# A change to a kernel

A Trainium2 kernel in raw Bass for eight cores. Each change is traced through the code before it is run; then its result is given, and at the end why.

## The inputs

From the reference program:

~~~python
D_MODEL = 1024
BATCH = 8
SEQ = 2048
DEPTH = 1
DEC_BATCH = 128
DEC_SEQ = 8
D_CONV = 512
CONV_WIDTH = 31
HG_HEADS = 4
HG_DK = 128
HG_DV = 128
D_HGRN = HG_HEADS * HG_DK
MEM_HEADS = 4
MEM_HEAD_DIM = 128
D_MEM = MEM_HEADS * MEM_HEAD_DIM
N_MEM = 256
N_BRANCH = 3
D_FF = -(-(8 * D_MODEL) // (3 * 256)) * 256
CHUNK = 32
EPS = 1e-6
D_IN = 2 * D_CONV + 4 * D_HGRN + D_MEM + N_BRANCH * D_MODEL
def setup_inputs(seed: int = 0) -> dict:
    key = jax.random.key(seed)
    ks = iter(jax.random.split(key, 32))
    def nrm(shape, scale):
        return jax.random.normal(next(ks), shape, jnp.float32) * scale
    def gain(shape):
        return 1.0 + nrm(shape, 0.02)
    return {
        'x_prompt': nrm((BATCH, SEQ, D_MODEL), 1.0),
        'x_sample': nrm((DEC_BATCH, DEC_SEQ, D_MODEL), 1.0),
        'mem_prompt': nrm((BATCH, N_MEM, D_MODEL), 1.0),
        'state_conv': nrm((DEPTH, DEC_BATCH, CONV_WIDTH - 1, D_CONV), 0.5),
        'state_hgrn': nrm((DEPTH, DEC_BATCH, HG_HEADS, HG_DK, HG_DV), 0.3),
        'cache_mem_k': nrm((DEPTH, DEC_BATCH, N_MEM, MEM_HEADS, MEM_HEAD_DIM), 1.0),
        'cache_mem_v': nrm((DEPTH, DEC_BATCH, N_MEM, MEM_HEADS, MEM_HEAD_DIM), 1.0),
        'norm_pre_mix': gain((DEPTH, D_MODEL)),
        'norm_post_mix': gain((DEPTH, D_MODEL)),
        'norm_pre_ffn': gain((DEPTH, D_MODEL)),
        'norm_post_ffn': gain((DEPTH, D_MODEL)),
        'w_in': nrm((DEPTH, D_MODEL, D_IN), D_MODEL ** -0.5),
        'conv_w': nrm((DEPTH, CONV_WIDTH, D_CONV), CONV_WIDTH ** -0.5),
        'conv_b': nrm((DEPTH, D_CONV), 0.02),
        'conv_ln_g': gain((DEPTH, D_CONV)),
        'conv_ln_b': nrm((DEPTH, D_CONV), 0.02),
        'w_conv_out': nrm((DEPTH, D_CONV, D_MODEL), D_CONV ** -0.5),
        'hg_lb_logits': nrm((DEPTH + 1, D_HGRN), 0.5),
        'hg_norm_g': gain((DEPTH, HG_DV)),
        'w_hg_out': nrm((DEPTH, D_HGRN, D_MODEL), D_HGRN ** -0.5),
        'mem_norm_g': gain((DEPTH, D_MODEL)),
        'w_mem_kv': nrm((DEPTH, D_MODEL, 2 * D_MEM), D_MODEL ** -0.5),
        'w_mem_out': nrm((DEPTH, D_MEM, D_MODEL), D_MEM ** -0.5),
        'w_out': nrm((DEPTH, D_MODEL, D_MODEL), D_MODEL ** -0.5),
        'w_ffn_gate': nrm((DEPTH, D_MODEL, D_FF), D_MODEL ** -0.5),
        'w_ffn_up': nrm((DEPTH, D_MODEL, D_FF), D_MODEL ** -0.5),
        'w_ffn_down': nrm((DEPTH, D_FF, D_MODEL), D_FF ** -0.5),
    }
~~~

## The kernel

This version passes the check below. Parts that the changes do not touch are left out, as marked.

~~~python
from contextlib import ExitStack
import numpy as np
import ml_dtypes
import concourse.bass as bass
import concourse.mybir as mybir
from concourse.bass_utils import run_bass_kernel_spmd
F32 = mybir.dt.float32
BF16 = mybir.dt.bfloat16
AF = mybir.ActivationFunctionType
ALU = mybir.AluOpType
AX = mybir.AxisListType
EPS = 1e-6
# ... lines 13 to 23 left out
    def up(self, *ev):
        self.n += self.step
        self.seen[(self.name,) + ev] = self.n
        return self.sem, self.step
    def at(self, *ev):
        return self.sem, (self.known[(self.name,) + ev] if self.known else self.step)
class Group:
    def __init__(self, gi, name, kind, tiles):
        self.gi, self.name, self.kind, self.tiles = gi, name, kind, tiles
        self.W = 128 * len(tiles)
GROUPS = [Group(g, "p%d" % g, "p", list(range(4 * g, 4 * g + 4))) for g in range(4)] + [Group(4, "s", "s", [16])]
SG = GROUPS[4]
def build_program(known):
# ... lines 37 to 39 left out
        return nc.dram_tensor(name, list(shape), dt, kind="ExternalInput").ap()
    def dout(name, shape, dt=F32):
        return nc.dram_tensor(name, list(shape), dt, kind="ExternalOutput").ap()
    def dint(name, shape, dt=BF16):
        return nc.dram_tensor(name, list(shape), dt, kind="Internal").ap()
# ... lines 45 to 51 left out
    w1 = {nm: din("w1" + nm, [128, 8, 512]) for nm in W1_COLS}
# ... lines 53 to 78 left out
    with st:
# ... lines 80 to 93 left out
        lbt = sb("lbt", [128, 4, 4], F32)
# ... lines 95 to 97 left out
        Vbp = sb("Vbp", [128, 2, 512], BF16)
# ... lines 99 to 102 left out
        decs = sb("decs", [128, 4, 16], F32)
        dpre = sb("dpre", [128, 16, 3], F32)
        dsuf = sb("dsuf", [128, 16, 3], F32)
        dtile = sb("dtile", [128, 4, 4], F32)
        Q = [st.enter_context(nc.psum_tensor("Q%d" % i, [128, 1024], F32)) for i in range(4)]
        def bank(b):
            return Q[b // 2][:, 512 * (b % 2):512 * (b % 2) + 512]
# ... lines 110 to 120 left out
        def W(nm):
            return rb(W1[nm] * KB, 8, 512)
# ... lines 123 to 132 left out
        def Kp(G, h):
            return page(1, G, h)
# ... lines 135 to 138 left out
        Kpall = rf(116 * KB, 2048).rearrange("p (n c i) -> p n c i", n=16, c=4)
        KV = rb(132 * KB, 16, 544)
        KV4 = KV.rearrange("p n (b i) -> p n b i", i=32)
# ... lines 142 to 151 left out
        kinvs, kends = rb(114 * KB, 4, 128), rb(115 * KB, 4, 128)
# ... lines 153 to 155 left out
        qdall = rb(149 * KB, 2048).rearrange("p (n c i) -> p n c i", n=16, c=4)
        qtall = rb(153 * KB, 2048).rearrange("p (n c i) -> p n c i", n=16, c=4)
        qt = rb(153 * KB, 4, 512)
        def ogT(G):
            return rb(153 * KB, 4, G.W)
        def vb(tt):
            return rb(157 * KB + KB * tt, 512)
# ... lines 163 to 193 left out
        wmk, wmv, memT = rb(73 * KB, 8, 512), rb(100 * KB, 8, 512), rb(81 * KB, 8, 256)
        gMem = rf(173 * KB, 1024)
        def kvp(i):
            return rf((173, 175, 177, 85)[i] * KB, 512)
# ... lines 198 to 242 left out
        w1_in = {nm: counter("w1_" + nm, 16) for nm in W1}
        bf_done = {nm: counter("bf_" + nm, 16) for nm in ("mix", "cache", "ffn")}
        x_in = [counter("x_in%d" % i, 16) for i in range(6)]
        kv_out = counter("kv_out", 16)
        hT_out = counter("hT_out", 16)
        br_out = [counter("br_out%d" % i, 16) for i in range(3)]
# ... lines 249 to 268 left out
        proj_done = counter("proj_done")
# ... lines 270 to 280 left out
        mem_ready = counter("mem_ready")
        act_step = counter("act_step")
# ... lines 283 to 285 left out
        v_ready = counter("v_ready")
# ... lines 287 to 301 left out
        setup_dve = counter("setup_dve")
        dve_step = counter("dve_step")
# ... lines 304 to 307 left out
        qd_ready = counter("qd_ready")
        kw_ready = counter("kw_ready")
# ... lines 310 to 320 left out
        vb_ready = counter("vb_ready")
# ... lines 322 to 325 left out
        kinv_ready = counter("kinv_ready")
        dtab_ready = counter("dtab_ready")
# ... lines 328 to 337 left out
        for i_, n_ in enumerate((0, 1, 2, 3, "m0", "m1")):
# ... lines 339 to 343 left out
        x_slot = {2: 2, 3: 3, "m0": 4, "m1": 5}
# ... lines 345 to 350 left out
        def before(n):
            order = [0, 1, 2, 3, "m0", "m1"] + list(range(4, 17))
# ... lines 353 to 356 left out
        def tensor_program(pe):
# ... lines 358 to 361 left out
            def mm(out, pairs, start=True, stop=True):
                ins = None
                n = len(pairs)
                for i, (a, b) in enumerate(pairs):
                    ins = pe.matmul(out, lhsT=a, rhs=b, start=(start and i == 0), stop=(stop and i == n - 1))
                return ins
            def norm_T(n):
                pe.wait_ge(*h_ready.at(n))
                b = hbank(n)
                take(b)
                pb = bank(b).bitcast(BF16)
                for k in range(8):
                    ins = pe.transpose(pb[:, 128 * k:128 * k + 128], hbv(n)[:, 128 * k:128 * k + 128], identb[:])
                ins.then_inc(*tr_done.up("h", n))
                held[b] = hT_ready.at(n)
# ... lines 377 to 382 left out
            def memory_kv():
                pe.wait_ge(*wkv_in.at(1, 3))
                pe.wait_ge(*hT_ready.at("m1"))
                for mt in range(2):
                    for e, wv in ((0, wmk), (1, wmv)):
                        b = (4, 5, 6, 3)[2 * mt + e]
                        take(b)
                        mm(bank(b), [(memT[:, k, 128 * mt:128 * mt + 128], wv[:, k, :]) for k in range(8)]).then_inc(*proj_done.up("kv", mt, e))
                        held[b] = mem_ready.at("kv", mt, e)
                for m in range(2):
                    take(4 + m)
                    for h in (2 * m, 2 * m + 1):
                        ins = mm(bank(4 + m)[:, 256 * (h % 2):256 * (h % 2) + 256], [(wmk[:, k, 128 * h:128 * h + 128], memT[:, k, :]) for k in range(8)])
                    ins.then_inc(*proj_done.up("kT", m))
                    held[4 + m] = mem_ready.at("kT", m)
            for n in GROUPS[0].tiles:
                norm_T(n)
            ring = [0, 1, 2, 7]
            turn = [0]
            def next_bank():
                b = ring[turn[0] % 4]
                turn[0] += 1
                take(b)
                return b
            def stage_proj(G):
                hT, Wg = hTv(G), G.W
                pe.wait_ge(*hT_ready.at(G.tiles[-1]))
                def feat(nm, h):
                    return [(W(nm)[:, k, 128 * h:128 * h + 128], hT[:, k, :]) for k in range(8)]
# ... lines 412 to 428 stand in the diff
                    held[b] = act_step.at(G.name, "thf", h)
                    b = next_bank()
# ... lines 431 to 442 stand in the diff
                for j in range(4):
                    b = next_bank()
                    mm(bank(b)[:, 0:Wg], feat("cb", j)).then_inc(*proj_done.up(G.name, "cb", j))
                    held[b] = th_ready.at(G.name, j)
                    b = next_bank()
                    mm(bank(b)[:, 0:Wg], feat("ca", j)).then_inc(*proj_done.up(G.name, "ca", j))
                    held[b] = u_ready.at(G.name, j)
                if G.gi >= 3:
                    b = next_bank()
                    mm(bank(b), tok("cb", len(G.tiles) - 1)).then_inc(*proj_done.up(G.name, "cb", "ut"))
                    held[b] = th_ready.at(G.name, "ut")
                    b = next_bank()
                    mm(bank(b), tok("ca", len(G.tiles) - 1)).then_inc(*proj_done.up(G.name, "ca", "ut"))
                    held[b] = u_ready.at(G.name, "ut")
                if G.gi == 0:
                    memory_kv()
                    pe.wait_ge(*w1_in["hgt"].at(3))
                for tt in range(len(G.tiles)):
                    b = next_bank()
                    mm(bank(b), tok("hgt", tt)).then_inc(*proj_done.up(G.name, "hgt", tt))
                    held[b] = hgt_ready.at(G.name, tt)
            def conv_part(G, J, bs, lo, hi):
# ... lines 465 to 470 left out
                for k in range(lo, hi):
                    for i in range(2):
                        for c in range(2):
                            j, rows, cols = 2 * J + c, slice(64 * i, 64 * i + 64), slice(64 * c, 64 * c + 64)
                            if G.kind == "p":
# ... lines 476 to 483 left out
            def ln_sums(G):
                pe.wait_ge(*conv_evac.at(G.name, 3))
                take(4)
                mm(bank(4)[:, 0:G.W], [(ones32[:], LF(G, j)) for j in range(4)])
                take(5)
                if G.kind == "p":
                    pe.wait_ge(*csq_ready.at(G.name))
                mm(bank(5)[:, 0:G.W], [(ones32[:], LK(G, j)) for j in range(3 if G.kind == "p" else 4)]).then_inc(*sums_done.up(G.name))
                held[4] = dve_step.at(G.name, "var")
                held[5] = dve_step.at(G.name, "var")
# ... lines 494 to 501 left out
            def stage_tiles(G):
# ... lines 503 to 520 left out
                def att_av(u):
# ... lines 522 to 524 left out
                    for e in range(2):
                        h = 2 * e2 + e
                        ins = mm(bank(2)[:, 128 * e:128 * e + 128],
                                 [(Vbp[:, mt, 128 * h:128 * h + 128], pT(u % 2)[:, 128 * (2 * e + mt):128 * (2 * e + mt) + 128]) for mt in range(2)])
# ... lines 529 to 531 left out
                for tt in range(4):
                    lo = 128 * tt
                    tap = 16 * (tt % 2)
                    pe.wait_ge(*kw_ready.at(G.name, "k4"))
# ... lines 536 to 541 left out
                    pe.wait_ge(*kw_ready.at(G.name, "all"))
# ... lines 543 to 552 left out
                    pe.wait_ge(*v_ready.at(G.name, 3))
                    take(6)
                    if G.gi == 0 and tt == 0:
                        pe.wait_ge(*setup_dve.at("Sbf"))
# ... lines 557 to 691 left out
            for G in GROUPS:
                Pv = GROUPS[G.gi - 1] if G.gi else None
                pe.wait_ge(*hT2_in[G.gi % 2].at(G.gi))
                for d in range(8):
                    for br in range(3):
# ... lines 697 to 702 left out
                        mm(bank(n % 2)[:, 0:G.W], [(wg2(d, br, k), hT2(G)[:, k, :]) for k in range(8)]
                           ).then_inc(*proj_done.up(G.name, "g", n))
                        held[n % 2] = th_ready.at(G.name, "g", n)
                        take(2 + n % 2)
                        mm(bank(2 + n % 2)[:, 0:G.W], [(wbo(d, br, j), br2(G, br)[:, j, :]) for j in range(4)]
                           ).then_inc(*proj_done.up(G.name, "p", n))
# ... lines 709 to 713 left out
                    if G.kind == "s" and d % 2 and d >= 3:
# ... lines 715 to 719 left out
            def down(G, tt):
                ti = G.tiles[tt]
                for hf in range(2):
# ... lines 723 to 728 left out
                    held[b] = dve_step.at("ffn", ti)
                ins.then_inc(*down_done.up(ti))
            for G in GROUPS:
                pe.wait_ge(*h2T_in[G.gi % 2].at(G.gi))
                for j in range(22):
# ... lines 734 to 738 left out
                    mm(bank(b)[:, 0:G.W], [(wfg(i)[:, k, po:po + 128], h2T(G)[:, k, :]) for k in range(8)]).then_inc(*proj_done.up(G.name, "fg", j))
                    held[b] = sg_ready.at(G.name, j)
                    take(b + 1)
                    mm(bank(b + 1)[:, 0:G.W], [(wfu(i)[:, k, po:po + 128], h2T(G)[:, k, :]) for k in range(8)]).then_inc(*proj_done.up(G.name, "fu", j))
# ... lines 743 to 749 left out
        def scalar_program(act):
# ... lines 751 to 759 left out
            def norm_evac(n, dst):
                act.wait_ge(*tr_done.at("h", n))
                act.copy(dst, bank(hbank(n)).bitcast(BF16).rearrange("p (k t) -> p k t", k=8)).then_inc(*hT_ready.up(n))
            def group_evac(G, tt):
                norm_evac(G.tiles[tt], hTv(G)[:, :, 128 * tt:128 * tt + 128])
# ... lines 765 to 767 left out
            act.copy(vecT[:].rearrange("p j k -> p (j k)"), bank(0)[:, 0:144]).then_inc(*setup_act.up("vec"))
# ... lines 769 to 772 left out
            norm_sq("m0")
            group_evac(GROUPS[0], 2)
            norm_sq("m1")
            group_evac(GROUPS[0], 3)
            act.wait_ge(*setup_dve.at("l"))
# ... lines 778 to 780 left out
            def next_bank():
                b = ring[turn[0] % 4]
                turn[0] += 1
                return bank(b)
            def ln_silu(G, j):
                act.wait_ge(*ln_ready.at(G.name, j))
                act.activation(out=(cTp if G.kind == "p" else cTs)[:, j, :], in_=LF(G, j), func=AF.Silu, scale=vecT[:, j, 32:33], bias=vecT[:, j, 33:34]
                               ).then_inc(*cT_ready.up(G.name, j))
            def ln_root(G):
                act.wait_ge(*dve_step.at(G.name, "var"))
                act.wait_ge(*setup_pool.at("one"))
                act.activation(out=ln_var(G), in_=ln_var(G), func=AF.Sqrt, bias=powc[:, 1:2]).then_inc(*root_ready.up(G.name))
            def stage_proj(G):
                Wg = G.W
                Pv = GROUPS[G.gi - 1] if G.gi else None
                def key_windows(h):
                    if h == 3 and G.kind == "p":
                        act.wait_ge(*qd_ready.at(G.name, 3))
                        if Pv:
                            act.wait_ge(*br_out[1].at(Pv.gi))
                        act.copy(qtall[:, :, 0, :], qdall[:, :, 0, :])
                    act.wait_ge(*kinv_ready.at(G.name, h))
                    if G.kind == "p":
# ... lines 804 to 814 stand in the diff
                    act.wait_ge(*act_step.at(G.name, "thf", h))
                    act.activation(out=Kp(G, h), in_=Fp(G, h), func=AF.Identity, scale=lbt[:, 3, h:h + 1], bias=lbt[:, 2, h:h + 1]).then_inc(*act_step.up(G.name, "k", h))
                    act.activation(out=Fp(G, h), in_=Fp(G, h), func=AF.Identity, scale=lbt[:, 2, h:h + 1], bias=lbt[:, 1, h:h + 1]).then_inc(*f_ready.up(G.name, h))
                    act.wait_ge(*proj_done.at(G.name, "q", h))
# ... lines 819 to 833 stand in the diff
                        act.wait_ge(*u_ready.at(G.name, j - 2))
                    act.activation(out=thp(j % 2)[:, 0:Wg], in_=next_bank()[:, 0:Wg], func=AF.Tanh, scale=0.5).then_inc(*th_ready.up(G.name, j))
# ... lines 836 to 843 stand in the diff
                    if G.kind == "s":
                        act.wait_ge(*conv_out.at("p"))
                    act.activation(out=thp(0), in_=next_bank(), func=AF.Tanh, scale=0.5).then_inc(*th_ready.up(G.name, "ut"))
                    next_bank()
                if G.gi == 0:
                    for mt in range(2):
                        for e in range(2):
                            act.wait_ge(*proj_done.at("kv", mt, e))
                            act.copy(kvp(2 * mt + e), bank((4, 5, 6, 3)[2 * mt + e])).then_inc(*mem_ready.up("kv", mt, e))
# ... lines 853 to 867 stand in the diff
                    act.activation(out=LF(G, j), in_=bank(b), func=AF.Identity, scale=0.5, bias=vecT[:, j, 31:32]).then_inc(*conv_evac.up(G.name, j))
                else:
                    act.activation(out=LF(G, j), in_=bank(b)[:, 0:G.W], func=AF.Identity, scale=0.5, bias=vecT[:, j, 31:32])
                    act.activation(out=LK(G, j), in_=bank(b)[:, 0:G.W], func=AF.Square, scale=0.5, bias=vecT[:, j, 31:32]).then_inc(*conv_evac.up(G.name, j))
            def o_squares(G, tt):
                if G.kind == "p":
                    act.wait_ge(*o_done.at(G.name, tt))
                else:
                    act.wait_ge(*tr_done.at("o", "s"))
# ... lines 877 to 881 left out
            def og_evac(G, tt):
                act.wait_ge(*tr_done.at("og", G.name, tt))
                act.copy(ogT(G)[:, :, 128 * tt:128 * tt + 128], bank(4).bitcast(BF16)[:, 0:512].rearrange("p (h t) -> p h t", h=4)).then_inc(*ogT_ready.up(G.name, tt))
            def stage_tiles(G):
# ... lines 886 to 897 left out
                def pT_evac(u):
# ... lines 899 to 901 left out
                    act.copy(pT(u % 2), bank(2).bitcast(BF16)[:, 0:512]).then_inc(*pT_ready.up(G.name, u))
                def av_evac(u):
                    tt, e2 = divmod(u, 2)
                    act.wait_ge(*mix_done.at(G.name, u))
                    act.copy(omT(G)[:, 2 * e2:2 * e2 + 2, 128 * tt:128 * tt + 128], bank(2)[:, 0:256].rearrange("p (h t) -> p h t", h=2)).then_inc(*om_ready.up(G.name, u))
                def kT_evac(tt):
# ... lines 908 to 910 left out
                    act.copy(kT, bank(3).bitcast(BF16)[:, 0:512]).then_inc(*kT_ready.up(G.name, tt))
                if nt:
                    norm_sq(nt[0])
                if G.gi == 0:
                    act.wait_ge(*kv_out.at("all"))
                    act.wait_ge(*vb_ready.at(1))
# ... lines 917 to 937 left out
            def stage_sample(G):
# ... lines 939 to 941 left out
                act.wait_ge(*kw_ready.at("s", "all"))
# ... lines 943 to 951 left out
                def state_bf(bq):
# ... lines 953 to 955 left out
                    act.copy(S0b[bq % 2].rearrange("p s v -> p (s v)"), S0f[bq].rearrange("p s v -> p (s v)")).then_inc(*s0b_ready.up(bq))
# ... lines 957 to 964 left out
                def pT_evac(q_):
# ... lines 966 to 968 left out
                    act.copy(pT(q_ % 2)[:, 0:256], bank(2).bitcast(BF16)[:, 0:256]).then_inc(*pT_ready.up("s", q_))
# ... lines 970 to 976 left out
                act.wait_ge(*conv_out.at("all"))
# ... lines 978 to 989 left out
                act.copy(omT(G).rearrange("p h t -> p (h t)"), bank(3)).then_inc(*om_ready.up("s", 0))
# ... lines 991 to 1013 left out
            for G in GROUPS:
                Pv = GROUPS[G.gi - 1] if G.gi else None
                for d in range(8):
                    for br in range(3):
                        n = 3 * d + br
                        act.wait_ge(*proj_done.at(G.name, "g", n))
# ... lines 1020 to 1048 left out
            for G in GROUPS:
                for j in range(22):
# ... lines 1051 to 1053 left out
                    act.wait_ge(*proj_done.at(G.name, "fg", j))
# ... lines 1055 to 1067 left out
        def vector_program(dve):
            def own(*ev):
                return dve_step.up(*ev)
            def norm_h(n, gain):
                dve.wait_ge(*rstd_ready.at(n))
                if n in (2, 3, "m0", "m1"):
                    dve.wait_ge(*tr_done.at("h", {2: 0, 3: 1, "m0": 2, "m1": "m0"}[n]))
                dve.scalar_tensor_tensor(hbv(n), xt(x_slot[n]), nst(nst_of[n])[1], gain, op0=ALU.mult, op1=ALU.mult).then_inc(*h_ready.up(n))
            dve.memset(ones32[:], 1.0).then_inc(*setup_dve.up("ones"))
            dve.memset(startp[:], 0.0).then_inc(*setup_dve.up("st0"))
            dve.wait_ge(*setup_dve.at("st0"))
            dve.memset(startp[:].rearrange("p (c i) -> p c i", i=32)[:, :, 0], 1.0).then_inc(*setup_dve.up("st"))
            dve.memset(rb(87 * KB, 4 * 608), 0.0).then_inc(*setup_dve.up("UB"))
            dve.wait_ge(*gain_in.at(0))
            norm_h(0, gA[:])
            norm_h(1, gA[:])
            dve.wait_ge(*setup_act.at("vec"))
            dve.tensor_tensor(lbt[:, 0, :], vecT[:, :, 34], vecT[:, :, 35], op=ALU.subtract).then_inc(*setup_dve.up("l"))
            norm_h(2, gA[:])
            norm_h(3, gA[:])
            dve.wait_ge(*ident_in.at(1))
            dve.tensor_tensor(ident64, identf[:, 0:64], identf[:, 64:128], op=ALU.add).then_inc(*setup_dve.up("id64"))
            dve.memset(S32[:], 0.0).then_inc(*setup_dve.up("S32"))
            dve.memset(Sbf[:], 0.0).then_inc(*setup_dve.up("Sbf"))
            dve.memset(KV4[:, :, 1:3, :], 0.0).then_inc(*setup_dve.up("KV0"))
            dve.memset(KV4[:, :, 5, :], 0.0).then_inc(*setup_dve.up("KV"))
            dve.wait_ge(*setup_act.at("lb"))
            dve.tensor_scalar(lbt[:, 1, :], lbt[:, 0, :], 0.25, 0.75, op0=ALU.mult, op1=ALU.add).then_inc(*setup_dve.up("a"))
            dve.tensor_scalar(lbt[:, 2, :], lbt[:, 0, :], -0.25, 0.25, op0=ALU.mult, op1=ALU.add).then_inc(*setup_dve.up("b"))
            dve.tensor_scalar(lbt[:, 3, :], lbt[:, 0, :], 0.25, -0.25, op0=ALU.mult, op1=ALU.add).then_inc(*setup_dve.up("nb"))
            dve.wait_ge(*setup_dve.at("id64"))
            for j in range(4):
                dve.tensor_tensor(diag[j], ident64.unsqueeze(1).to_broadcast([128, 31, 64]),
                                  vecT[:, j, 0:31].unsqueeze(2).to_broadcast([128, 31, 64]), op=ALU.mult).then_inc(*diag_ready.up(j))
            dve.wait_ge(*consts_in.at("all"))
            dve.wait_ge(*gain_in.at(4))
            norm_h("m0", gMem)
            ring = [0, 1, 2, 7]
            turn = [0]
            def next_bank():
                b = ring[turn[0] % 4]
                turn[0] += 1
                return bank(b)
            def ln_center(G):
                mean, var = ln_mean(G), ln_var(G)
                dve.wait_ge(*sums_done.at(G.name))
                dve.tensor_scalar(mean, bank(4)[:, 0:G.W], 1.0 / 512, None, op0=ALU.mult).then_inc(*own(G.name, "mean"))
                dve.wait_ge(*dve_step.at(G.name, "mean"))
                dve.tensor_tensor(var, mean, mean, op=ALU.mult).then_inc(*own(G.name, "msq"))
                dve.wait_ge(*dve_step.at(G.name, "msq"))
                dve.scalar_tensor_tensor(var, bank(5)[:, 0:G.W], 1.0 / 512, var, op0=ALU.mult, op1=ALU.subtract).then_inc(*own(G.name, "var"))
                for j in range(4):
                    dve.tensor_tensor(LF(G, j), LF(G, j), mean, op=ALU.subtract).then_inc(*own(G.name, "cen", j))
            def ln_scale(G):
                var = ln_var(G)
                dve.wait_ge(*root_ready.at(G.name))
                dve.reciprocal(var, var).then_inc(*own(G.name, "rln"))
                dve.wait_ge(*dve_step.at(G.name, "rln"))
                for j in range(4):
                    dve.tensor_tensor(LF(G, j), LF(G, j), var, op=ALU.mult).then_inc(*ln_ready.up(G.name, j))
            def stage_proj(G):
# ... lines 1129 to 1131 left out
                CH = 32 if G.kind == "p" else 8
                s0 = startp[:] if G.kind == "p" else startss
                def decay(h):
                    P = Pp(G, h % 2)
                    dve.wait_ge(*f_ready.at(G.name, h))
                    if h >= 2:
                        dve.wait_ge(*dve_step.at(G.name, "rP", h - 2))
                    dve.tensor_tensor_scan(P, s0, Fp(G, h), 1.0, op0=ALU.max, op1=ALU.mult
                                           ).then_inc(*scan_ready.up(G.name, h))
                    dve.wait_ge(*scan_ready.at(G.name, h))
                    dve.tensor_copy(decs[:, h, :], P.rearrange("p (c i) -> p c i", i=CH)[:, :, CH - 1]).then_inc(*own(G.name, "dec", h))
                    dve.wait_ge(*q_ready.at(G.name, h))
                    dve.tensor_tensor(qdec(G)[:, h, :], Qp(G, h), P, op=ALU.mult).then_inc(*qd_ready.up(G.name, h))
                    dve.reciprocal(Fp(G, h), P).then_inc(*own(G.name, "rP", h))
                def gated(j):
                    next_bank()
                    ca = next_bank()[:, 0:Wg]
                    dve.wait_ge(*th_ready.at(G.name, j))
                    dve.wait_ge(*proj_done.at(G.name, "ca", j))
                    if G.kind == "p":
                        dve.scalar_tensor_tensor(UB[:, j, 30:542], thp(j % 2), 1.0, ca, op0=ALU.add, op1=ALU.mult).then_inc(*u_ready.up(G.name, j))
# ... lines 1153 to 1161 stand in the diff
                        dve.wait_ge(*dve_step.at(G.name, "carry"))
                    else:
                        dve.memset(startss, 0.0).then_inc(*own("s", "st0"))
# ... lines 1165 to 1179 stand in the diff
                    next_bank()
                    ca = next_bank()
                    dve.wait_ge(*th_ready.at(G.name, "ut"))
                    dve.wait_ge(*proj_done.at(G.name, "ca", "ut"))
                    dve.scalar_tensor_tensor(thp(0), thp(0), 1.0, ca, op0=ALU.add, op1=ALU.mult).then_inc(*u_ready.up(G.name, "ut"))
# ... lines 1185 to 1217 stand in the diff
                for h in range(4):
                    sl = slice(128 * h, 128 * h + 128)
                    ins = dve.scalar_tensor_tensor(og[:, sl], obank(G)[:, sl], ors[:, h:h + 1], HG(G, tt)[:, sl], op0=ALU.mult, op1=ALU.mult)
                ins.then_inc(*og_ready.up(G.name, tt))
            def stage_tiles(G):
                nt = next_tiles(G)
                def maxes(u):
                    mx, rs = mxs(u % 2)
                    dve.wait_ge(*score_done.at(G.name, "at", u))
                    dve.tensor_reduce(out=mx, in_=bank(7).rearrange("p (h m) -> p h m", h=2), axis=AX.X, op=ALU.max).then_inc(*own(G.name, "max", u))
                    dve.wait_ge(*dve_step.at(G.name, "max", u))
                    dve.tensor_scalar(mx, mx, -SCALE, None, op0=ALU.mult).then_inc(*max_ready.up(G.name, u))
                def probs(u):
                    mx, rs = mxs(u % 2)
                    dve.wait_ge(*exp_ready.at(G.name, u))
                    dve.reciprocal(rs, rs).then_inc(*own(G.name, "rs", u))
                    dve.wait_ge(*dve_step.at(G.name, "rs", u))
# ... lines 1235 to 1240 left out
                for tt in range(4):
# ... lines 1242 to 1244 left out
                    dve.tensor_tensor(sm.rearrange("p (h t) -> p h t", h=4), bank(4).rearrange("p (h t) -> p h t", h=4),
                                      causp[:].unsqueeze(1).to_broadcast([128, 4, 128]), op=ALU.mult).then_inc(*sm_ready.up(G.name, tt))
                    probs(2 * tt)
                    maxes(2 * tt + 1)
                    if tt < len(nt):
                        norm_h(nt[tt], gA[:])
# ... lines 1251 to 1253 left out
                    ins.then_inc(*own(G.name, "S32", tt))
                    dve.wait_ge(*dve_step.at(G.name, "S32", tt))
# ... lines 1256 to 1261 left out
            def stage_sample(G):
                dve.wait_ge(*score_done.at("s", "hg", 0))
                dve.tensor_tensor(sm.rearrange("p (h t) -> p h t", h=4), bank(0).rearrange("p (h t) -> p h t", h=4),
                                  causs[:].unsqueeze(1).to_broadcast([128, 4, 128]), op=ALU.mult).then_inc(*sm_ready.up("s", 0))
                ln_center(G)
                ln_scale(G)
                def masked_q(q_):
# ... lines 1269 to 1272 left out
                    for h in range(4):
                        dve.tensor_tensor(qms[:, 128 * h:128 * h + 128].rearrange("p (s l) -> p s l", s=4),
                                          qT(G)[:, h, 32 * q_:32 * q_ + 32].unsqueeze(1).to_broadcast([128, 4, 32]),
                                          seqm[:].rearrange("p (s l) -> p s l", s=4), op=ALU.mult).then_inc(*qm_ready.up(q_, h))
                def maxes(q_):
                    dve.wait_ge(*score_done.at("s", "at", q_))
                    dve.tensor_reduce(out=mx4[0:32, :], in_=Q[3][0:32, :].rearrange("p (h m) -> p h m", h=4), axis=AX.X, op=ALU.max).then_inc(*own("s", "max", q_))
                    dve.wait_ge(*dve_step.at("s", "max", q_))
                    dve.tensor_scalar(mx4[0:32, :], mx4[0:32, :], -SCALE, None, op0=ALU.mult).then_inc(*max_ready.up("s", q_))
                def probs(q_):
                    dve.wait_ge(*exp_ready.at("s", q_))
                    dve.reciprocal(rs4[0:32, :], rs4[0:32, :]).then_inc(*own("s", "rs", q_))
                    dve.wait_ge(*dve_step.at("s", "rs", q_))
# ... lines 1286 to 1301 left out
                dve.wait_ge(*conv_out.at("all"))
                dve.wait_ge(*exp_ready.at("s", 3))
                dve.tensor_copy(oTs.rearrange("p h t -> p (h t)"), bank(4)).then_inc(*own("s", "oT"))
                dve.wait_ge(*dve_step.at("s", "oT"))
# ... lines 1306 to 1314 left out
            def post(ti):
                dve.wait_ge(*rstd_ready.at(("w", ti)))
                dve.scalar_tensor_tensor(tmp2, Q[2][:, :], nst(nst_of[("w", ti)])[1], gPost, op0=ALU.mult, op1=ALU.mult).then_inc(*own("post", ti))
                dve.wait_ge(*dve_step.at("post", ti))
# ... lines 1319 to 1327 left out
            for G in GROUPS:
                Pv = GROUPS[G.gi - 1] if G.gi else None
                for d in range(8):
                    A = acc2(d % 2)[:, 0:G.W]
                    for br in range(3):
# ... lines 1333 to 1336 left out
                        dve.wait_ge(*proj_done.at(G.name, "p", n))
                        dve.scalar_tensor_tensor(A if br == 0 else t_, t_, 1.0, pr, op0=ALU.add, op1=ALU.mult).then_inc(*own(G.name, "gp", n))
                        if br == 1:
                            dve.wait_ge(*dve_step.at(G.name, "gp", n))
                            dve.tensor_tensor(A, A, t_, op=ALU.add).then_inc(*mg_ready.up(G.name, d, 1))
                        elif br == 2:
                            dve.wait_ge(*dve_step.at(G.name, "gp", n))
# ... lines 1344 to 1347 left out
                    if G.kind == "s":
# ... lines 1349 to 1360 left out
            def ffn_post(ti):
# ... lines 1362 to 1364 left out
                dve.scalar_tensor_tensor(tmp3, Q[2 + ti % 2][:, :], nst(nst_of[("F", ti)])[1], gA[:], op0=ALU.mult, op1=ALU.mult).then_inc(*own("ffn", ti))
                dve.wait_ge(*dve_step.at("ffn", ti))
# ... lines 1367 to 1370 left out
            for G in GROUPS:
                for j in range(22):
# ... lines 1373 to 1376 left out
                    dve.wait_ge(*proj_done.at(G.name, "fu", j))
# ... lines 1378 to 1386 left out
        def gpsimd_program(pool):
# ... lines 1388 to 1402 left out
                            b_kt[:, 16 * (k // 2):16 * (k // 2) + 16, :], ckT[:, 16 * (k // 2):16 * (k // 2) + 16, :])
                    else:
                        c1 = min(k + 4096, N_LATE)
                        dst, src = b_late[:, k:c1], w_late[:, k:c1]
                    pool.dma_start(out=dst, in_=src).then_inc(*bf_done[nm].up(k))
            pool.memset(powc[:, 0:1], -0.5).then_inc(*setup_pool.up("half"))
            pool.memset(powc[:, 1:2], EPS).then_inc(*setup_pool.up("one"))
            pool.wait_ge(*x_in[1].at(1))
            def weights(dst, src, landed, *ev):
# ... lines 1412 to 1425 stand in the diff
            weights(W("ca"), w1["ca"], w1_in["ca"])
            weights(wmk, wkv[0], wkv_in, 0)
            weights(wmv, wkv[1], wkv_in, 1)
            weights(W("hgt"), w1["hgt"], w1_in["hgt"])
            pool.wait_ge(*consts_in.at("all"))
            def stage_proj(G):
                for h in range(4):
                    pool.wait_ge(*dve_step.at(G.name, "rP", h))
                    pool.tensor_tensor(Kp(G, h), Kp(G, h), Fp(G, h), op=ALU.mult).then_inc(*kinv_ready.up(G.name, h))
                if G.kind == "p":
                    D = decs[:].rearrange("p h (t c) -> p (h t) c", c=4)
                    pool.wait_ge(*dve_step.at(G.name, "dec", 3))
                    pool.tensor_copy(dpre[:, :, 0], D[:, :, 0])
                    pool.tensor_tensor(dpre[:, :, 1], D[:, :, 0], D[:, :, 1], op=ALU.mult).then_inc(*pool_step.up(G.name, "d1"))
                    pool.tensor_copy(dsuf[:, :, 2], D[:, :, 3])
                    pool.tensor_tensor(dsuf[:, :, 1], D[:, :, 2], D[:, :, 3], op=ALU.mult).then_inc(*pool_step.up(G.name, "d2"))
                    pool.wait_ge(*pool_step.at(G.name, "d1"))
                    pool.tensor_tensor(dpre[:, :, 2], dpre[:, :, 1], D[:, :, 2], op=ALU.mult).then_inc(*pool_step.up(G.name, "d3"))
                    pool.wait_ge(*pool_step.at(G.name, "d2"))
                    pool.tensor_tensor(dsuf[:, :, 0], D[:, :, 1], dsuf[:, :, 1], op=ALU.mult)
                    pool.wait_ge(*pool_step.at(G.name, "d3"))
                    pool.tensor_tensor(dtile[:].rearrange("p h t -> p (h t)"), dpre[:, :, 2], D[:, :, 3], op=ALU.mult).then_inc(*dtab_ready.up(G.name))
                to_bf16(1)
                for tt in range(len(G.tiles)):
                    pool.wait_ge(*hgt_ready.at(G.name, tt))
                    v = HG(G, tt).rearrange("p (h d) -> p h d", h=4)
                    pool.tensor_tensor(v, v, hgb[:].unsqueeze(1).to_broadcast([128, 4, 128]), op=ALU.mult).then_inc(*hgg_ready.up(G.name, tt))
            def o_root(G, tt):
# ... lines 1454 to 1456 left out
                pool.tensor_tensor(ors, osq, powc[:, 0:1].to_broadcast([128, 4]), op=ALU.pow).then_inc(*rstd_ready.up("o", G.name, tt))
            def squares(G, J):
                if J == 0 and G.gi:
                    pool.wait_ge(*br_out[0].at(G.gi - 1))
# ... lines 1461 to 1471 left out
            for G in GROUPS:
                stage_proj(G)
                if G.kind == "p":
# ... lines 1475 to 1482 left out
                else:
                    for bq in range(8):
                        pool.wait_ge(*s0b_ready.at(bq))
                        sv = S0f[bq].rearrange("p (s h) v -> p s h v", s=2)
                        dv = decs[:, :, 2 * bq:2 * bq + 2].rearrange("p h s -> p s h").unsqueeze(3).to_broadcast([128, 2, 4, 128])
# ... lines 1488 to 1495 left out
        def sync_program(sp):
# ... lines 1497 to 1499 left out
            def x_load(n):
# ... lines 1501 to 1503 left out
                elif n not in (0, 1, 2, 3, "m0", "m1"):
                    sp.wait_ge(*h_ready.at(n - 2))
                src = mem[128 * (i - 4):128 * (i - 4) + 128, :] if n in ("m0", "m1") else x_all[128 * n:128 * n + 128, :]
# ... lines 1507 to 1512 left out
            for n in (1, 2, 3, "m0", "m1"):
                x_load(n)
            cs = [(causp[:], c_causp), (causs[:], c_causs), (crows[:], c_crows), (seqm[:], c_seqm), (hgb[:], hgn.partition_broadcast(128))]
            for i, (dst, src) in enumerate(cs):
                sp.dma_start(out=dst, in_=src).then_inc(*consts_in.up("all" if i == len(cs) - 1 else i))
# ... lines 1518 to 1524 left out
            def store_br(b, G, src):
                sp.dma_start(out=br_d[b, G.gi, :, :, 0:G.W], in_=src).then_inc(*br_out[b].up(G.gi))
            store_hT(GROUPS[0])
            for mt in range(2):
                for e, dst in ((0, o_mk), (1, o_mv)):
                    sp.wait_ge(*mem_ready.at("kv", mt, e))
                    sp.dma_start(out=dst[128 * mt:128 * mt + 128, :], in_=kvp(2 * mt + e)).then_inc(*kv_out.up("all" if mt and e else (mt, e)))
            sp.dma_start(out=o_ncs[:, 0:22, :], in_=sconv[:, 8:30, :]).then_inc(*sconv_out.up(0))
            for G in GROUPS[:4]:
# ... lines 1534 to 1537 left out
                if G.gi == 3:
                    sp.wait_ge(*dve_step.at(G.name, "ut"))
# ... lines 1540 to 1789 left out
    return tuple(np.ascontiguousarray(a, np.float32) for a in (yp, ys, ncp, nhp, mk, mv, ncs, nhs))
~~~

## The check

Each version is built for the chip and then run in the instruction-level simulator with its race detector on. The run must end, and the outputs must be finite and agree with the reference within bounds. A version can fail by a data race, a semaphore race, a deadlock, NaN or inf, wrong values, a read of memory that it has not written, or a refusal by the build. The simulator fills memory that was never written with NaN and refuses most reads of bytes that still belong to an earlier tile. The race detector takes semaphore waits and drains, with what follows from them, as order. Queue order serves between TensorE's matmuls and transposes, except in the row-tile case below; on another engine it does not order a compute instruction's write after an earlier compute instruction's read, whatever the distance. It also counts as data races, when nothing orders them, two engines on one PSUM bank and 32-partition quadrant, reads included; two matmuls from different row tiles of one tiling mode into one bank and quadrant; and two Pool instructions in which different Q7 cores both read or both write the same 16 partitions, the cores being counted from each operand's start partition. A wait on an engine's compute instruction covers its earlier compute instructions. Most reads of SBUF or PSUM bytes last written under another tensor's name are refused, padding included.

## Change 1, to the kernel above

~~~diff
--- before.py
+++ after.py
@@ -412,17 +412,8 @@
                 def tok(nm, tt):
                     return [(hT[:, k, 128 * tt:128 * tt + 128], W(nm)[:, k, :]) for k in range(8)]
                 if G.gi == 0:
-                    pe.wait_ge(*w1_in["i"].at(3))
-                for tt in range(len(G.tiles)):
-                    b = next_bank()
-                    mm(bank(b), tok("i", tt)).then_inc(*proj_done.up(G.name, "v", tt))
-                    held[b] = v_ready.at(G.name, tt)
-                if G.gi == 0:
-                    norm_T("m0")
                     pe.wait_ge(*w1_in["f"].at(3))
                     pe.wait_ge(*w1_in["q"].at(3))
-                else:
-                    ln_sums(GROUPS[G.gi - 1])
                 for h in range(4):
                     b = next_bank()
                     mm(bank(b)[:, 0:Wg], feat("f", h)).then_inc(*proj_done.up(G.name, "f", h))
@@ -431,12 +422,21 @@
                     mm(bank(b)[:, 0:Wg], feat("q", h)).then_inc(*proj_done.up(G.name, "q", h))
                     held[b] = q_ready.at(G.name, h)
                 if G.gi == 0:
-                    norm_T("m1")
+                    norm_T("m0")
                     pe.wait_ge(*w1_in["mq"].at(3))
+                else:
+                    ln_sums(GROUPS[G.gi - 1])
                 for h in range(4):
                     b = next_bank()
                     mm(bank(b)[:, 0:Wg], feat("mq", h)).then_inc(*proj_done.up(G.name, "mq", h))
                     held[b] = mq_ready.at(G.name, h)
+                if G.gi == 0:
+                    norm_T("m1")
+                    pe.wait_ge(*w1_in["i"].at(3))
+                for tt in range(len(G.tiles)):
+                    b = next_bank()
+                    mm(bank(b), tok("i", tt)).then_inc(*proj_done.up(G.name, "v", tt))
+                    held[b] = v_ready.at(G.name, tt)
                 if G.gi == 0:
                     pe.wait_ge(*w1_in["ca"].at(3))
                     pe.wait_ge(*w1_in["cb"].at(3))
@@ -804,11 +804,8 @@
                         act.copy(KV4[:, 4 * h:4 * h + 4, 0:13:4, :], Kpall[:, 4 * h:4 * h + 4, :, :]).then_inc(*ki_ready.up(G.name, h))
                     else:
                         act.copy(kinvs[:, h, :], Kp(G, h)).then_inc(*ki_ready.up(G.name, h))
-                for tt in range(len(G.tiles)):
-                    act.wait_ge(*proj_done.at(G.name, "v", tt))
-                    act.copy(vb(tt), next_bank()).then_inc(*v_ready.up(G.name, tt))
                 if G.gi == 0:
-                    norm_evac("m0", memT[:, :, 0:128])
+                    act.wait_ge(*setup_dve.at("nb"))
                 for h in range(4):
                     act.wait_ge(*proj_done.at(G.name, "f", h))
                     act.activation(out=Fp(G, h), in_=next_bank()[:, 0:Wg], func=AF.Tanh, scale=0.5).then_inc(*act_step.up(G.name, "thf", h))
@@ -819,15 +816,22 @@
                     if Pv and h == 0:
                         act.wait_ge(*og_ready.at(Pv.name, 3))
                     act.activation(out=Qp(G, h), in_=next_bank()[:, 0:Wg], func=AF.Silu).then_inc(*q_ready.up(G.name, h))
-                    if Pv and h == 0:
-                        ln_root(Pv)
                 if G.gi == 0:
-                    norm_evac("m1", memT[:, :, 128:256])
+                    norm_evac("m0", memT[:, :, 0:128])
                 for h in range(4):
                     act.wait_ge(*proj_done.at(G.name, "mq", h))
                     if Pv and h == 0:
                         act.wait_ge(*br_out[2].at(Pv.gi))
                     act.copy(qT(G)[:, h, :], next_bank()[:, 0:Wg]).then_inc(*mq_ready.up(G.name, h))
+                    if Pv and h == 1:
+                        ln_root(Pv)
+                if G.gi == 0:
+                    norm_evac("m1", memT[:, :, 128:256])
+                for tt in range(len(G.tiles)):
+                    act.wait_ge(*proj_done.at(G.name, "v", tt))
+                    act.copy(vb(tt), next_bank()).then_inc(*v_ready.up(G.name, tt))
+                key_windows(0)
+                key_windows(1)
                 for j in range(4):
                     act.wait_ge(*proj_done.at(G.name, "cb", j))
                     if j >= 2:
@@ -836,8 +840,8 @@
                     next_bank()
                     if Pv:
                         ln_silu(Pv, j)
-                    if j >= 2:
-                        key_windows(j - 2)
+                    if j < 2:
+                        key_windows(2 + j)
                 if G.gi >= 3:
                     act.wait_ge(*proj_done.at(G.name, "cb", "ut"))
                     act.wait_ge(*u_ready.at(G.name, 2))
@@ -853,15 +857,10 @@
                     for m in range(2):
                         act.wait_ge(*proj_done.at("kT", m))
                         act.copy(KTp[:, 2 * m:2 * m + 2, :].rearrange("p h m -> p (h m)"), bank(4 + m)).then_inc(*mem_ready.up("kT", m))
-                key_windows(2)
                 for tt in range(len(G.tiles)):
                     act.wait_ge(*proj_done.at(G.name, "hgt", tt))
                     act.wait_ge(*qd_ready.at(G.name, tt if G.kind == "p" else 3))
                     act.activation(out=HG(G, tt), in_=next_bank(), func=AF.Silu).then_inc(*hgt_ready.up(G.name, tt))
-                    if tt == 1:
-                        key_windows(3)
-                if G.kind == "s":
-                    key_windows(3)
             def conv_out_(G, j, b):
                 act.wait_ge(*conv_done.at(G.name, j // 2))
                 if G.kind == "p":
@@ -1153,9 +1152,31 @@
                     else:
                         dve.scalar_tensor_tensor(ubs[:, j, :, 30:38], thp(j % 2)[:, 0:128].rearrange("p (s t) -> p s t", s=16), 1.0,
                                                  ca.rearrange("p (s t) -> p s t", s=16), op0=ALU.add, op1=ALU.mult).then_inc(*u_ready.up(G.name, j))
-                if G.gi == 0:
-                    norm_h("m1", gMem)
-                else:
+                def windows_a():
+                    D = decs[:].rearrange("p h (t c) -> p (h t) c", c=4)
+                    dve.wait_ge(*dtab_ready.at(G.name))
+                    dve.wait_ge(*qd_ready.at(G.name, 3))
+                    if G.gi:
+                        dve.wait_ge(*br_out[1].at(G.gi - 1))
+                    dve.tensor_tensor(qtall[:, :, 1:4, :], qdall[:, :, 1:4, :], dpre[:].unsqueeze(3).to_broadcast([128, 16, 3, 32]), op=ALU.mult).then_inc(*own(G.name, "qt"))
+                    dve.wait_ge(*kinv_ready.at(G.name, 3))
+                    dve.tensor_tensor(KV4[:, :, 3:12:4, :], Kpall[:, :, 0:3, :], D[:, :, 0:3].unsqueeze(3).to_broadcast([128, 16, 3, 32]), op=ALU.mult).then_inc(*own(G.name, "adj"))
+                    dve.tensor_tensor(KV4[:, :, 16, :], Kpall[:, :, 3, :], D[:, :, 3].unsqueeze(2).to_broadcast([128, 16, 32]), op=ALU.mult)
+                    dve.wait_ge(*dve_step.at(G.name, "adj"))
+                    dve.tensor_tensor(KV4[:, :, 13:16, :], KV4[:, :, 3:12:4, :], dsuf[:].unsqueeze(3).to_broadcast([128, 16, 3, 32]), op=ALU.mult).then_inc(*kw_ready.up(G.name, "k4"))
+                def windows_b():
+                    D = decs[:].rearrange("p h (t c) -> p (h t) c", c=4)
+                    dve.tensor_tensor(KV4[:, :, 6:11:4, :], KV4[:, :, 3:8:4, :], D[:, :, 1:3].unsqueeze(3).to_broadcast([128, 16, 2, 32]), op=ALU.mult).then_inc(*own(G.name, "d2"))
+                    dve.wait_ge(*dve_step.at(G.name, "d2"))
+                    dve.tensor_tensor(KV4[:, :, 9, :], KV4[:, :, 6, :], D[:, :, 2].unsqueeze(2).to_broadcast([128, 16, 32]), op=ALU.mult).then_inc(*kw_ready.up(G.name, "all"))
+                def kends_s():
+                    dve.wait_ge(*kinv_ready.at(G.name, 3))
+                    dve.wait_ge(*dve_step.at(G.name, "dec", 3))
+                    for h in range(4):
+                        ins = dve.tensor_tensor(kends[:, h, :].rearrange("p (c i) -> p c i", i=8), Kp(G, h).rearrange("p (c i) -> p c i", i=8),
+                                                decs[:, h, :].unsqueeze(2).to_broadcast([128, 16, 8]), op=ALU.mult)
+                    ins.then_inc(*kw_ready.up("s", "all"))
+                if Pv:
                     dve.wait_ge(*conv_done.at(Pv.name, 1))
                     if G.kind == "p":
                         dve.tensor_copy(UB[:, :, 0:30], UB[:, :, 512:542]).then_inc(*own(G.name, "carry"))
@@ -1165,15 +1186,24 @@
                         dve.wait_ge(*dve_step.at("s", "st0"))
                         dve.memset(startss.rearrange("p (c i) -> p c i", i=8)[:, :, 0], 1.0).then_inc(*own("s", "st"))
                         dve.wait_ge(*dve_step.at("s", "st"))
-                    ln_center(Pv)
                 decay(0)
                 decay(1)
+                decay(2)
+                if Pv:
+                    ln_center(Pv)
+                else:
+                    norm_h("m1", gMem)
+                decay(3)
                 if Pv:
                     ln_scale(Pv)
-                decay(2)
+                if G.kind == "p":
+                    windows_a()
+                else:
+                    kends_s()
                 gated(0)
                 gated(1)
-                decay(3)
+                if G.kind == "p":
+                    windows_b()
                 gated(2)
                 gated(3)
                 if G.gi >= 3:
@@ -1185,33 +1215,11 @@
                     dve.wait_ge(*u_ready.at(G.name, "ut"))
                     dve.tensor_scalar(thp(0), thp(0), 0.5, None, op0=ALU.mult).then_inc(*own(G.name, "ut"))
                 turn[0] += len(G.tiles)
-                if G.kind == "p":
-                    D = decs[:].rearrange("p h (t c) -> p (h t) c", c=4)
-                    dve.wait_ge(*dtab_ready.at(G.name))
-                    dve.wait_ge(*qd_ready.at(G.name, 3))
-                    if G.gi:
-                        dve.wait_ge(*br_out[1].at(G.gi - 1))
-                    dve.tensor_tensor(qtall[:, :, 1:4, :], qdall[:, :, 1:4, :], dpre[:].unsqueeze(3).to_broadcast([128, 16, 3, 32]), op=ALU.mult).then_inc(*own(G.name, "qt"))
-                    dve.wait_ge(*kinv_ready.at(G.name, 3))
-                    dve.tensor_tensor(KV4[:, :, 3:12:4, :], Kpall[:, :, 0:3, :], D[:, :, 0:3].unsqueeze(3).to_broadcast([128, 16, 3, 32]), op=ALU.mult).then_inc(*own(G.name, "adj"))
-                    dve.tensor_tensor(KV4[:, :, 16, :], Kpall[:, :, 3, :], D[:, :, 3].unsqueeze(2).to_broadcast([128, 16, 32]), op=ALU.mult)
-                    dve.wait_ge(*dve_step.at(G.name, "adj"))
-                    dve.tensor_tensor(KV4[:, :, 13:16, :], KV4[:, :, 3:12:4, :], dsuf[:].unsqueeze(3).to_broadcast([128, 16, 3, 32]), op=ALU.mult).then_inc(*kw_ready.up(G.name, "k4"))
-                    dve.tensor_tensor(KV4[:, :, 6:11:4, :], KV4[:, :, 3:8:4, :], D[:, :, 1:3].unsqueeze(3).to_broadcast([128, 16, 2, 32]), op=ALU.mult).then_inc(*own(G.name, "d2"))
-                    dve.wait_ge(*dve_step.at(G.name, "d2"))
-                    dve.tensor_tensor(KV4[:, :, 9, :], KV4[:, :, 6, :], D[:, :, 2].unsqueeze(2).to_broadcast([128, 16, 32]), op=ALU.mult).then_inc(*kw_ready.up(G.name, "all"))
-                    if G.gi == 0:
-                        for mt in range(2):
-                            dve.wait_ge(*mem_ready.at("kv", mt, 1))
-                            dve.tensor_copy(Vbp[:, mt, :], kvp(2 * mt + 1)).then_inc(*vb_ready.up(mt))
-                        dve.wait_ge(*kv_out.at("all"))
-                else:
-                    dve.wait_ge(*kinv_ready.at(G.name, 3))
-                    dve.wait_ge(*dve_step.at(G.name, "dec", 3))
-                    for h in range(4):
-                        ins = dve.tensor_tensor(kends[:, h, :].rearrange("p (c i) -> p c i", i=8), Kp(G, h).rearrange("p (c i) -> p c i", i=8),
-                                                decs[:, h, :].unsqueeze(2).to_broadcast([128, 16, 8]), op=ALU.mult)
-                    ins.then_inc(*kw_ready.up("s", "all"))
+                if G.gi == 0:
+                    for mt in range(2):
+                        dve.wait_ge(*mem_ready.at("kv", mt, 1))
+                        dve.tensor_copy(Vbp[:, mt, :], kvp(2 * mt + 1)).then_inc(*vb_ready.up(mt))
+                    dve.wait_ge(*kv_out.at("all"))
             def o_gate(G, tt):
                 dve.wait_ge(*rstd_ready.at("o", G.name, tt))
                 dve.wait_ge(*hgg_ready.at(G.name, tt))
@@ -1412,14 +1420,14 @@
                 for k in range(0, 8, 2):
                     pool.dma_start(out=dst[:, k:k + 2, :], in_=src[:, k:k + 2, :]).then_inc(*landed.up(*ev, k // 2))
             pool.wait_ge(*setup_pool.at("one"))
-            weights(W("i"), w1["i"], w1_in["i"])
+            weights(W("f"), w1["f"], w1_in["f"])
             root(0, 1.0 / 1024, EPS)
             root(1, 1.0 / 1024, EPS)
-            weights(W("f"), w1["f"], w1_in["f"])
+            weights(W("q"), w1["q"], w1_in["q"])
             root(2, 1.0 / 1024, EPS)
-            weights(W("q"), w1["q"], w1_in["q"])
+            weights(W("mq"), w1["mq"], w1_in["mq"])
             root(3, 1.0 / 1024, EPS)
-            weights(W("mq"), w1["mq"], w1_in["mq"])
+            weights(W("i"), w1["i"], w1_in["i"])
             root("m0", 1.0 / 1024, EPS)
             weights(W("cb"), w1["cb"], w1_in["cb"])
             root("m1", 1.0 / 1024, EPS)
~~~

### Trace

1. Hunks in diff order.
- PE `stage_proj`: the ring order v, f/q, mq, cb/ca becomes f/q, mq, v, cb/ca. `norm_T("m0")` and `ln_sums(Pv)` move behind f/q, `norm_T("m1")` behind mq.
- ACT `stage_proj`: the same reorder. `setup_dve.at("nb")` is waited on, `ln_root(Pv)` goes after mq 1, and `key_windows(0..3)` (KV4, qtall, kinvs) move earlier.
- DVE `stage_proj`: the order is now decay 0,1,2, `ln_center` or `norm_h("m1")`, decay 3, `ln_scale`, `windows_a` or `kends_s`, gated 0,1, `windows_b`, gated 2,3. The Vbp copies stay last.
- Pool: weight loads go f, q, mq, i instead of i, f, q, mq.

2. Does the bank ring still agree between engines? In group 0, PE takes f0=0, q0=1, f1=2, q1=7, f2=0, q2=1, f3=2, q3=7, then mq 0,1,2,7, v 0,1,2,7, cb0=0, ca0=1. ACT calls `next_bank()` for f, q, mq, v, then cb with a spare call for ca, which is the same sequence. DVE enters `gated` after an offset set in left-out lines; the number of takes before cb0 is unchanged (12 plus the tile count). In group s, v is one bank on both engines. Each `held[b]` names the moved reader, so the ring closes.

3. Are the weights waited for? PE waits `w1_in["f"]`, `["q"]`, `["mq"]`, `["i"]` each `.at(3)`, 4 x 16 = 64 on its own counter, before its first use. The load order does not alter the values waited for.

4. Is lbt written before ACT reads it? Formerly `norm_evac("m0")` implied that DVE had passed the lbt lines. That block now comes later, but `act.wait_ge(*setup_dve.at("nb"))` precedes f0, and "nb" is the last of the a, b, nb writes. This closes.

5. Group 0 progress. `norm_h("m1")` waits `tr_done("h","m0")`, which PE posts after q3. q3 takes bank 7, held by `q_ready(1)`, which ACT gives without help from DVE after "nb". DVE's decays 0 to 2 need only f and q. PE's `norm_T("m1")` waits for h_ready m1, which comes after decay 2 and rstd m1. Pool's `root("m1")` stands before Pool's stage_proj and waits for no decay in the printed lines. ACT evacuates m0 after q3 and m1 after mq3, each after the transposes that PE issues in that same place. No cycle.

6. Later groups. Does ln_sums behind f/q block? It needs `conv_evac` and `csq_ready` of Pv, produced before stage_proj. DVE's `ln_center` waits `sums_done` after decay 2, whose f and q precede the sums on PE. ACT's `ln_root` after mq 1 waits "var"; PE has already issued the sums and mq 0,1. `ln_scale` waits `root_ready` after decay 3, whose f_ready and q_ready are earlier on ACT. `ln_silu(Pv,0)` follows. No cycle.

7. Key windows. `key_windows(0)` and `(1)` need Pool's kinv, hence rP 0 and 1. `(2)` follows cb0 and `(3)` follows cb1, with decays 2 and 3 issued before gated(0). Could ACT at cb1 wait for DVE while DVE waits for ACT? `windows_a` waits dtab, qd 3, kinv 3 and br_out[1]; Pool supplies dtab from "dec" 3 without `ki_ready`. gated(0) waits th 0, which ACT gave before key_windows(2). This closes, subject to br_out[1].

8. br_out[1]. ACT's key_windows(3) and DVE's windows_a now wait on the og store of Pv before ln_silu 2 and 3 are issued; before, ACT waited after all four. If SP queued the store of cT(Pv) ahead of the og store, this would be a cycle. The SP store lines after 1534 are left out. The mq copy already waited `br_out[2].at(Pv.gi)` before any ln_silu, so at least the memory-branch store precedes cT's. No og_evac stands in ACT's stage_proj, so ogT is complete before it begins. Nothing printed makes the cycle; it remains possible only in unseen lines.

9. Accesses inside the windows. ACT writes KV4 blocks 0, 4, 8, 12. DVE writes 3, 7, 11, 16, 13 to 15, 6, 10, 9. These are disjoint. `adj` is waited for before blocks 13:16, and that wait also covers windows_b's read of 3 and 7; "d2" is waited for before block 9. Pool's `dsuf[:, :, 0]` has no increment, but dtab_ready is posted later on Pool and covers it. k4 is still counted before all.

10. Does writing KV4 earlier meet the last group's PE reads? ACT waits proj_done of this group, and DVE waits f_ready, which follows from it; both cover PE's earlier instructions. qtall shares 153 KB with ogT, and br_out[1] is still waited for in both writers. D and dpre are next overwritten a group later, behind kw_ready and PE.

11. vb (157 to 161 KB) is written later than before. PE's `v_ready.at(G.name, 3)` is explicit in stage_tiles, and the previous readers precede this group's projections on PE. The sample's read lines are left out.

12. `kends_s` waits kinv 3 and dec 3, reads Kp and decs, and writes 115 KB. Fp of the previous prompt group there has been consumed by Pool's earlier kinv, and LF(Pv) cannot share the Fp page: ACT wrote Fp pages in the old order while LF was still in use.

13. Aliases that the old order protected. Setup slots 4 and 5 hold x for m0 and m1, at left-out addresses. Fp, Kp and Qp are now written before `norm_evac("m0")`, and "nb" is posted before `norm_h("m0")`, so slot 4 in those pages would race. Slot 5 cannot lie there, since the old order never ordered those ACT writes against `norm_h("m1")`. Nor can `Pp(G, 0)` be slot 5 or gMem (173 KB): the first scan had no wait covering that read. qdall, at 149 KB, and `Pp(G, 1)` are not excluded by this reasoning. qtall's writers follow decay 3, hence norm_h m1; vb follows m1's evacuation, qT only m0's.

14. LK likewise: Fp, Kp and Qp of the new group now precede the sums that read LK(Pv). Its address is left out. `squares` waits `br_out[0]`, which suggests bytes shared with cT rather than with these pages, and cT is written only after ln_scale, hence after the sums.

15. Weighing. Bank ring, counters, lbt and windows all close, and the printed lines hold no cycle and no unordered pair. The riskiest new access is ACT's Fp write without m0's evacuation ahead of it; its lbt operands close at the "nb" wait, while the slot and LK addresses remain unseen. A pass is the forecast, with a data race through a hidden alias as the main alternative and a store-order deadlock second.

Verdict before the run: it passes the check (chance of passing: 70 in 100).

### Result

The version passed the check. It also gave the right result on a Trainium2 chip.

## Why change 1 passed

A near version failed with a data race:

~~~text
RaceCondition: Single-core race (core 0)
READ(lbt) without proper synchronization with prior op WRITE(lbt) which is DVE instruction #16, but this READ is only synchronized with DVE instructions through #9.
Prior Instruction I-11654 : DVE TensorScalarPtr out=[dt.float32@lbt_set+8:[[16, 128], [1, 4]]] in=[dt.float32@lbt_set:[[16, 128], [1, 4]], -0.25, 0.25] op0=AluOpType.mult reverse0=False op1=AluOpType.add reverse1=False apply_transpose=False is_tensor_scalar_addr=False is_scalar_tensor_tensor=False is_tensor_tensor_scan=False negate_second_output=False  update:S[setup_dve]++1
[cut]
~~~

From that version to this one:

~~~diff
--- before.py
+++ after.py
@@ -805,4 +805,6 @@
                     else:
                         act.copy(kinvs[:, h, :], Kp(G, h)).then_inc(*ki_ready.up(G.name, h))
+                if G.gi == 0:
+                    act.wait_ge(*setup_dve.at("nb"))
                 for h in range(4):
                     act.wait_ge(*proj_done.at(G.name, "f", h))
~~~

The change could most easily have broken at ACT's first gate activations in group 0. They read `lbt[:, 3, h:h + 1]`, `lbt[:, 2, h:h + 1]` and `lbt[:, 1, h:h + 1]`, which DVE writes, posting "a", "b" and "nb". Before the change, `norm_evac("m0", memT[:, :, 0:128])` stood ahead of them. Its wait on `tr_done.at("h", "m0")` follows PE's wait on `h_ready`, and DVE issues `norm_h("m0", gMem)` after the lbt writes, so that chain ordered the reads. The change moves the evacuation behind the f/q loop. In its place stands `act.wait_ge(*setup_dve.at("nb"))`; "nb" is the last of the three, and a wait on an engine's compute instruction covers its earlier compute instructions.

The near version differs only in lacking that wait. Its message names a READ of lbt against the DVE write `-0.25, 0.25`, the "b" row at `lbt_set+8`, "only synchronized with DVE instructions through #9" while the write is #16. The reading instruction is cut from the message; likely it is one of the two Identity activations that use row 2.

The rule comes from the message and the check: order between engines needs a semaphore wait or a drain, or what follows from them. The Trainium skill's overview likewise says engines run in parallel and synchronize only through semaphores.

The trace in hindsight. Step 4 decided it, naming both the lost protection in `norm_evac("m0")` and the wait that replaces it.

Step 12 holds in "ACT wrote Fp pages in the old order while LF was still in use": in the old order DVE's `ln_scale(Pv)` waited for `ln_root(Pv)`, which ACT issued after its first Fp writes, and ACT's `ln_silu(Pv, j)` read LF after all of them. A shared page would have spoiled LF in the version that passed, although the page addresses are left out.

Steps 8, 11, 13 and 14 rest partly on left-out store lines, reads or addresses. The simulator pass settles their doubts for the detector: no cycle through `br_out[1]` and no race through a hidden alias. On the chip, the result was also right.

To carry over. When a reorder moves an evacuation behind other work on the same engine, list what its wait ordered by implication, here constants written during setup, and check that a direct wait on their last write precedes the first read.
